# A change to a kernel

A Trainium2 kernel in raw Bass. Each change is traced through the code before it is run; then its result is given, and at the end why.

## The inputs

From the reference program:

~~~python
D_MODEL = 1024
BATCH = 1
SEQ = 256
DEPTH = 1
HEAD_DIM = 64
N_MOBA_HEADS = 8
N_FOX_HEADS = 8
MOBA_WIDTH = N_MOBA_HEADS * HEAD_DIM
FOX_WIDTH = N_FOX_HEADS * HEAD_DIM
MOBA_BLOCK = 256
MOBA_TOPK = 3
Q_CHUNK = 128
ROPE_THETA = 500000.0
ROPE_DIM = HEAD_DIM // 4
D_FF = 11 * D_MODEL // 4
CONV_WIDTH = 3
NORM_EPS = 1e-6
N_BRANCH = 2
NEG_INF = -1e30
IN_SPLITS = (MOBA_WIDTH, MOBA_WIDTH, MOBA_WIDTH, FOX_WIDTH, FOX_WIDTH, FOX_WIDTH, N_FOX_HEADS, N_BRANCH * D_MODEL)
IN_COLS = sum(IN_SPLITS)
HG_HEADS = 4
HG_DK = 128
HG_DV = 128
HG_WIDTH = HG_HEADS * HG_DV
SA_HEADS = 4
SA_DH = 64
SA_WIDTH = SA_HEADS * SA_DH
MEM_HEADS = 4
MEM_DH = 64
MEM_WIDTH = MEM_HEADS * MEM_DH
MIX_WIDTH = HG_WIDTH + SA_WIDTH + MEM_WIDTH
IDX_HEADS = 8
IDX_DH = 64
TOPK_MAX = 256
N_MEM = 256
D_FF_2 = -(-8 * D_MODEL // (3 * 256)) * 256
CHUNK = 64
Q_BLOCK = 128
EPS = 1e-6
IN_WIDTH = sum(IN_SIZES)
f32 = jnp.float32
_drawn_inputs = setup_inputs
def setup_inputs(seed=0):
    out = dict(first_inputs(seed))
    for name, value in second_inputs(seed + 1).items():
        if name != "x":
            out[name + "_2"] = value
    return out
def setup_inputs(seed=0):
    import zlib
    import numpy as np
    out = dict(_drawn_inputs(seed))
    spreads = {}
    factors = {'attn_norm_g': 3.549,
     'b_gate': 2.778,
     'moba_q_norm_g': 8.0,
     'moba_k_norm_g': 8.0,
     'fox_q_norm_g': 7.358,
     'fox_k_norm_g': 8.0,
     'ffn_norm_g': 3.018,
     'ffn_conv_b': 3.978,
     'norm_mix_2': 3.853,
     'norm_mem_2': 26.456,
     'norm_ffn_2': 13.374,
     'hg_out_gain_2': 24.698,
     'sa_q_gain_2': 193.725,
     'sa_k_gain_2': 182.107,
     'mem_q_gain_2': 27.622,
     'mem_k_gain_2': 34.664}
    for name, (base, spread) in spreads.items():
        noise = np.random.default_rng([zlib.crc32(name.encode()), seed]).standard_normal(out[name].shape)
        drawn = base * np.exp(spread * noise) if base else spread * noise
        out[name] = __import__('jax').numpy.asarray(drawn.astype(out[name].dtype))
    for name, factor in factors.items():
        out[name] = (out[name] * factor).astype(out[name].dtype)
    return out
~~~

## The kernel

This version passes the check below. Parts that the changes do not touch are left out, as marked.

~~~python
import numpy as np
from contextlib import ExitStack
import concourse.bass as bass
from concourse import mybir
from concourse.alu_op_type import AluOpType as ALU
ACT = mybir.ActivationFunctionType
AX = mybir.AxisListType
F32 = mybir.dt.float32
F32R = mybir.dt.float32r
P = 128
D = 1024
S = 256
T = S // P
# ... lines 14 to 38 left out
C_HC = 0
C_HM = C_HC + 9 * P
C_HEND = C_HM + 8 * P
def constants():
    c, g = np.zeros((P, C_END), np.float32), np.zeros((P, C_HEND), np.float32)
# ... lines 44 to 49 left out
    g[:, C_HC:C_HC + P] = s > t
    for n in range(LEVELS):
# ... lines 52 to 54 left out
        g[:, C_HC + (n + 1) * P:C_HC + (n + 2) * P] = np.where(late, (s > mid) & (s <= t), (s > t) & (s <= mid))
        same = s // (2 * half) == t // (2 * half)
        g[:, C_HM + n * P:C_HM + (n + 1) * P] = same & late & (s <= mid)
    g[:, C_HC + 8 * P:C_HC + 9 * P] = s <= t
# ... lines 59 to 68 left out
def plan():
# ... lines 70 to 115 left out
    for n, c, w in (("hf", 512, 512), ("hq", 0, 512), ("hi", 1024, 512), ("iqb", 3072, 328), ("sviq", 2560, 512),
# ... lines 117 to 127 left out
        self.known, self.now, self.seen, self.sem, self.loop = known, {}, {}, sem, None
# ... lines 129 to 146 left out
    def at(self, family, step, i=0):
        return self.sem(family), self.value(family, step, i)
# ... lines 149 to 158 left out
def program(nc, dram, out, known):
    groups, chunks = plan()
    ctx = ExitStack()
    sems = {}
    def sem(name):
        if name not in sems:
            sems[name] = ctx.enter_context(nc.semaphore("s_" + name.replace(" ", "_")))
        return sems[name]
    cnt = Count(known, sem)
    done, at = cnt.mark, cnt.at
    with ctx:
        def sb(name, shape, dt=F32, where=ctx):
            return where.enter_context(nc.sbuf_tensor("b_" + name, shape, dt))
# ... lines 172 to 177 left out
        a0 = ExitStack()
        spare0, spare1 = [sb(f"spare{n}", [P, KT * S], where=a0) for n in range(2)]
        a0.close()
# ... lines 181 to 187 left out
        hgain = sb("hgain", [P, 8, DH])
        vec = sb("vec", [4 * FT, P])
        vT = sb("vT", [P, 4 * FT])
        bf = sb("bf", [P, 8])
        ss = sb("ss", [P, 16 + 2 * len(NORMS)])
        ms = sb("ms", [P, 16 + 2 * len(NORMS)])
        rs = sb("rs", [P, 16 + 2 * len(NORMS)])
        nt = sb("nt", [P, 16 + 2 * len(NORMS)])
        mx = sb("mx", [P, 24, T])
        nm = sb("nm", [P, 24, T])
        sm = sb("sm", [P, 24, T])
        rc = sb("rc", [P, 24, T])
        lf = sb("lf", [P, T, 8])
        lt = sb("lt", [P, 2, T, 8])
        c8 = sb("c8", [P, S])
        rp = sb("rp", [P, 4, T, 8, 8])
        og = sb("og", [P, P])
        a1 = ExitStack()
        qT = [sb(f"qT{n}", [P, 4, S], where=a1) for n in range(2)]
        kT = [sb(f"kT{n}", [P, 4, S], where=a1) for n in range(2)]
        va = [sb(f"v{n}", [P, T, 512], where=a1) for n in range(2)]
        gates = sb("gates", [P, T, 2 * D], where=a1)
        qraws = [sb(f"qraw{n}", [P, T, 512], where=a1) for n in range(2)]
        sq = sb("sq", [P, T, 512], where=a1)
        Sm = [sb(f"Sm{n}", [P, 384], where=a1) for n in range(2)]
        PT = [sb("PT", [P, 384], where=a1), rp.rearrange("p a t h d -> p (a t h d)")[:, 0:384]]
        pick = sb("pick", [P, 8, P], where=a1)
        raw_of = {"mk": qraws[1], "qa": qraws[0], "ka": qraws[1], "qb": qraws[0], "kb": qraws[1]}
        memx = gates[:, :, 0:D]
        memg = gates[:, 0, D:2 * D]
        a1.close()
        a2 = ExitStack()
        ahi = sb("ahi", [P, FT, S], F32R, where=a2)
        alo = sb("alo", [P, FT, S], F32R, where=a2)
        y = sb("y", [P, 4, S], where=a2)
        e = sb("e", [P, 4, S], where=a2)
# ... lines 224 to 230 stand in the diff
        hkT = sb("hkT", [P, 4, S], where=a3)
        dec = sb("dec", [P, 8, P], where=a3)
        qd, kd = sb("qd", [P, LEVELS, P], where=a3), sb("kd", [P, LEVELS, P], where=a3)
        masked = sb("masked", [P, 8, P], where=a3)
# ... lines 235 to 240 stand in the diff
        madd = sb("madd", [P, 384], where=a3)
# ... lines 242 to 247 stand in the diff
        rel = [spare0[:, 1024:1408], spare0[:, 1408:1792]]
        sco, work = spare1[:, 0:384], spare1[:, 384:768]
        ikk = spare1[:, 768:1024].rearrange("p (t n) -> p t n", t=T)
        itok = spare1[:, 1024:2048].rearrange("p (t n) -> p t n", t=T)
        Sn, PTn = [spare0[:, 0:512], spare0[:, 512:1024]], spare1[:, 1024:1536]
        flat = dec.rearrange("p l t -> p (l t)")
        So = [flat[:, 0:384], flat[:, 512:896]]
        PTo = kd.rearrange("p l t -> p (l t)")[:, 0:384]
        a3.close()
        acc = [[ctx.enter_context(nc.psum_tensor(f"acc{p}{t}", [P, 512], F32)) for t in range(T)] for p in range(2)]
        XX = ctx.enter_context(nc.psum_tensor("banks", [P, 4, 512], F32))
        X = [XX[:, n, :] for n in range(4)]
        ident = cst[:, C_ID:C_ID + P]
        lhs_of = {"h": (hhi, hlo), "o": (ohi, olo), "act": (ahi, alo)}
        def rstd(k, t=None):
            c = 16 + 2 * NORMS.index(k)
            return slice(c, c + 2) if t is None else slice(c + t, c + t + 1)
        def head(j):
            r, h = slice(64 * (j % 2), 64 * (j % 2) + 64), (j - 16) % 4
            if j < 20:
                return sqkT[r, h // 2, :], sqkT[r, 2 + h // 2, :], sv[:, :, h * DH:h * DH + DH], False
            return mqT[r, h // 2, :], mkT[r, h // 2, :], mv[:, :, h * DH:h * DH + DH], True
        def probs(j):
            return (So if j < 20 else Sn)[j % 2]
        def probsT(j):
            return PTo if j < 20 else PTn
        def pair_probs(g, i):
            return Sm[i][:, :] if g % 2 else xn[:, i, 0:384]
        def part_end(name, c):
            g = groups[name]
            return g["at"][min(g["part"] * (c + 1), len(g["at"])) - 1]
        def block_of(j):
            return 4 + (j - 16) // 2
        T_BANKS = {"mk": [0], "qa": [2, 3], "ka": [0, 1], "qb": [0, 1], "kb": [0, 1], "sqk": [2, 3], "mq": [0]}
        HEADS2 = [20, 21, 22, 23, 16, 17, 18, 19]
        def before(j, n):
# ... lines 284 to 303 left out
        MIDST = {1: [("turn", "qb")], 2: [("turn", "kb")], 3: [("decay sums", 0)], 7: [("sums", "bra0")]}
# ... lines 305 to 317 left out
        MIX2 = [("gemm", "hi", 0), ("exp", "k"), ("sums", "hq"),
                ("gemm", "hi", 1), ("exp", "q"), ("turn", "hk"), ("sums", "hi"),
                ("gemm", "iqb", 0), ("turn", "hq"), ("decay", 0),
                ("gemm", "iqb", 1), ("pairs", 0), ("decay", 1), ("sums", "iqb"),
                ("gemm", "sviq", 0), ("pairs", 1), ("decay", 2),
                ("gemm", "sviq", 1), ("hout", 0), ("pairs", 2), ("decay", 3), ("sums", "sviq"),
                ("gemm", "mq", 0), ("turn", "iq"), *[("index", h) for h in range(4)], ("pairs", 3), ("decay", 4),
                ("gemm", "mq", 1), *[("index", h) for h in range(4, 8)], ("hout", 1), ("masked", 0), ("sums", "mq"),
                ("gemm", "sqk", 0), ("pairs", 4), ("decay", 5), ("turn", "mq"), ("best", 0), ("best", 1),
                ("scores", 20), ("gemm", "sqk", 1), ("divide", 20), ("pairs", 5), ("probs", 20), ("decay", 6),
                ("scores", 21), ("divide", 21), ("best", 2), ("pv", 20), ("best", 3), ("sums", "sqk"),
                ("gemm", "hg", 0), ("probs", 21), ("hout", 2), ("pairs", 6), ("pv", 21), ("decay", 7),
                ("scores", 22), ("divide", 22), ("best", 4), ("best", 5), ("turn", "sqk"), ("scores", 23), ("divide", 23),
                ("gemm", "hg", 1), ("pairs", 7), ("probs", 22), ("pv", 22), ("probs", 23), ("pv", 23), ("hout", 3),
                ("sums", "hg"), ("best", 6), ("best", 7), ("chosen", 0), ("hgrn norm", 0), ("log", "g"), ("scores", 16),
                ("exp", "g"), ("gemm", "wo2_0", 0), ("gemm", "wo2_1", 0), ("divide", 16), ("hgrn norm", 1), ("probs", 16),
# ... lines 334 to 348 left out
        def _(pe):
# ... lines 350 to 353 left out
            def full(ins, bank, step, i=0):
                done(ins, f"bank{bank} full", step, i)
            def gemm(name, c=None, i=0, norm=None):
                g = groups[name]
                hi, lo = lhs_of[g["lhs"]]
                p, turn, cols = g["idx"] % 2, g["idx"] // 2, g["n"]
                lastc = (g["kt"] - 1) // CK
                for c in range(lastc + 1) if c is None else range(g["part"] * c, min(g["part"] * (c + 1), lastc + 1)):
# ... lines 362 to 364 left out
                    for t in range(T):
# ... lines 366 to 369 left out
                        for k in range(nk):
                            kk = g["k0"] + g["ks"][c] + k
                            a, b = hi[:, kk, t * P:(t + 1) * P], lo[:, kk, t * P:(t + 1) * P]
# ... lines 373 to 413 left out
            def pair_scores(g):
# ... lines 415 to 420 left out
                if g == 4:
                    pe.wait_ge(*at("bank0 free", "decay sums"))
# ... lines 423 to 496 left out
            def ffn(m):
# ... lines 498 to 502 left out
                def pair(i, last):
# ... lines 504 to 508 left out
                    else:
                        pe.wait_ge(*at("act split", f"{m}", 0))
# ... lines 511 to 519 left out
                for c in range(1, -(-FT // (CK * PART))):
                    if c < PAIRS:
                        pe.wait_ge(*at("act split", f"{m}", c))
# ... lines 523 to 538 left out
            for kind, n, *rest in MIX1:
# ... lines 540 to 548 left out
                elif kind == "decay sums":
                    pe.wait_ge(*at("log forget", "0"))
                    claim(0, "decay sums")
                    nc.tensor.matmul(X[0][0:8, 0:S], lf[:, 0, :], cst[:, C_T8:C_T8 + S], start=True, stop=False)
                    full(nc.tensor.matmul(X[0][0:8, P:S], lf[:, 1, :], cst[:, C_T8:C_T8 + P], start=False, stop=True),
                         0, "decay sums")
# ... lines 555 to 560 left out
            pe.wait_ge(*at("bank2 free", "pv 7"))
            gemm("brb0", 1)
            gemm("brb1", 1)
            def merged_T(c):
                for t in range(T):
                    bank = 2 * c + t
                    pe.wait_ge(*at("merged", f"{c} {t}"))
                    claim(bank, "mergedT")
                    for b in range(4):
                        mm = nc.tensor.transpose(X[bank][:, b * P:(b + 1) * P],
                                                 xn[:, t, c * CN + b * P:c * CN + (b + 1) * P], ident)
                    full(mm, bank, "mergedT")
            merged_T(0)
            pe.wait_ge(*at("bank1 free", "mergedT"))
            gemm("wo1_0", 0)
            merged_T(1)
            pe.wait_ge(*at("bank3 free", "mergedT"))
            gemm("wo1_0", 1)
            before_norm("ffn1", "wo1_1")
            ffn(1)
            def index(h):
                r = slice(64 * (h % 2), 64 * (h % 2) + 64)
                claim(h % 2, f"index {h}")
                q = iqT[r, h // 2, :]
                nc.tensor.matmul(X[h % 2][:, 0:S], q[:, P:S], ikT[r, :], start=True, stop=True)
                mm = nc.tensor.matmul(X[h % 2][:, S:S + P], q[:, 0:P], ikT[r, 0:P], start=True, stop=True)
                full(mm, h % 2, f"index {h}")
            def turn(name):
                src, banks, _ = TURN2[name]
                ready = {"hk": ("hgrn k", "0"), "hq": ("hgrn q", "0")}.get(name, ("heads ready", name))
                tok_T(src, f"{name}T", moved("sviq", 1) if name == "iq" else at(*ready), banks, 2 * len(banks))
                if name == "iq":
                    claim(2, "ikT")
                    for t in range(T):
                        mm = nc.tensor.transpose(X[2][:, t * P:(t + 1) * P], ikk[:, t, :], ident)
                    full(mm, 2, "ikT")
# ... lines 597 to 610 stand in the diff
                pe.wait_ge(*at("k decayed", f"{u}"))
                for b in range(2):
                    claim(2 + b, f"pairs {u}")
                    for c in range(4):
                        n, ts = 4 * b + c, slice(t * P, (t + 1) * P)
                        k, q = (kd[:, n, :], qd[:, n, :]) if n < LEVELS else (hkT[:, h, ts], hqT[:, h, ts])
                        mm = nc.tensor.matmul(X[2 + b][:, c * P:(c + 1) * P], k, q, start=True, stop=True)
                    full(mm, 2 + b, f"pairs {u}")
                if t == 1:
                    claim(0, f"cross {h}")
                    full(nc.tensor.matmul(X[0][:, 0:P], kx[:, :], qx[:, :], start=True, stop=True), 0, f"cross {h}")
            def hgrn_out(h):
                pe.wait_ge(*moved("hi", 1))
                pe.wait_ge(*at("weights summed", f"{2 * h + 1}"))
                pe.wait_ge(*at("bank0 free", f"cross {h}"))
                claim(1, f"hout {h}")
                v = vh[:, :, h * P:(h + 1) * P]
                nc.tensor.matmul(X[1][:, 0:P], AT[:, 0, :], v[:, 0, :], start=True, stop=True)
                nc.tensor.matmul(X[1][:, P:2 * P], AT[:, 1, :], v[:, 1, :], start=True, stop=False)
                full(nc.tensor.matmul(X[1][:, P:2 * P], AT[:, 2, :], v[:, 0, :], start=False, stop=True), 1, f"hout {h}")
            after_norm("x2", "hf", "hq")
            for kind, n, *rest in MIX2:
                if kind == "gemm":
                    if (n, rest[0]) == ("wo2_0", 0):
                        pe.wait_ge(*at("bank3 free", "pv 23"))
                    if (n, rest[0]) == ("wo2_0", 1):
                        for blk, bank in OUT_BANK.items():
                            pe.wait_ge(*at(f"bank{bank} free", f"out {blk}T"))
                    gemm(n, *rest)
                elif kind == "turn":
                    turn(n)
                elif kind == "index":
                    index(n)
                elif kind == "decay":
                    hgrn_decay(n)
                elif kind == "pairs":
# ... lines 647 to 655 left out
                elif kind == "out":
                    tok_T(xn, f"out {n}T", at("hgrn normed", "0"), [OUT_BANK[n]], 2, n)
# ... lines 658 to 701 left out
        def _(act):
            A = nc.scalar.activation
# ... lines 704 to 707 left out
            def hi_one(n, i=0):
# ... lines 709 to 712 left out
                A(whi[:, n % SPLIT, 0:c["nk"], 0:c["n"]], raw[:, n % RAW, 0:c["nk"], 0:c["n"]], ACT.Copy)\
                    .then_inc(sem("hi ready"), 1)
# ... lines 715 to 718 left out
            def guess(step, cols):
                act.wait_ge(*at("mean square", step))
                done(A(rs[:, cols], ms[:, cols], ACT.Ln), "log", step)
                act.wait_ge(*at("log", step))
                done(A(rs[:, cols], rs[:, cols], ACT.Exp, scale=-0.5), "guess", step)
            def norm_squares(k, src, ready, junk):
                for t in range(T):
# ... lines 726 to 728 left out
                    done(A(junk, src[:, t, :], ACT.Square, accum_out=ss[:, rstd(k, t)]), "squares", f"{k} {t}")
            def norm_hi(k, hi, b):
                for t in range(T):
                    act.wait_ge(*at(f"bank{2 * t + b} full", f"{k}T"))
                    done(A(hi[:, 4 * b:4 * b + 4, t * P:(t + 1) * P],
                           X[2 * t + b].rearrange("p (c t) -> p c t", t=P), ACT.Copy),
                         "feature hi", f"{k} {2 * t + b}")
            def scaled(dst, a, func, k, t):
                return A(dst, a, func, scale=rs[:, rstd(k, t)])
            def root_in(k):
                act.wait_ge(*at("newton", f"{k} c"))
            def norm(k, last, hi, name, gain_name):
                norm_hi(k, hi, 0)
                hi_to(groups[last]["last"] + 4 * PART)
                norm_squares(k, x, lambda t: moved(last, t), y.rearrange("p c t -> p (c t)"))
                norm_hi(k, hi, 1)
# ... lines 745 to 751 left out
            def heads_in(name, src, sqs, k, n=512):
# ... lines 753 to 755 left out
                for t in range(T):
                    a = sums(act, name, t)
                    scaled(src[:, t, 0:n], a[:, 0:n], ACT.Copy, k, t)
                    if name == "mkv":
                        scaled(mv[:, t, :], a[:, 256:512], ACT.Copy, k, t)
                    leave(scaled(sqs[:, t, 0:n], a[:, 0:n], ACT.Square, k, t), name, t)
            def turned(dst, step, banks):
                for n, b in enumerate(banks):
                    act.wait_ge(*at(f"bank{b} full", f"{step}T"))
                    done(A(dst[:, 2 * n:2 * n + 2, :], X[b].rearrange("p (c t) -> p c t", t=S), ACT.Copy),
                         f"bank{b} free", f"{step}T")
            def pair_exps(g):
                act.wait_ge(*at("max ready", f"{g}"))
                for i in range(2):
                    pr, j = pair_probs(g, i), 2 * g + i
                    for t, c0, n in ((1, 0, S), (0, S, P)):
                        ins = A(pr[:, c0:c0 + n], pr[:, c0:c0 + n], ACT.Exp, bias=nm[:, j, t:t + 1], scale=DH ** -0.5,
                                accum_out=sm[:, j, t:t + 1])
                done(ins, "exps ready", f"{g}")
            def pair_out(g):
                if g:
                    act.wait_ge(*at("bank2 full", f"pv {g - 1}"))
                for i in range(2):
                    act.wait_ge(*at(f"bank{2 + i} full", f"probs {g}"))
                    done(A(PT[i][:, 0:384], X[2 + i][:, 0:384], ACT.Copy), f"bank{2 + i} free", f"probs {g}")
            def pair_pv_out(g):
                act.wait_ge(*at("bank2 full", f"pv {g}"))
                done(A(ohi[:, g, :], X[2][:, 0:S], ACT.Copy), "out hi", f"{g}")
            def exps(j):
# ... lines 785 to 788 left out
                for t, c0, n in ((1, 0, S), (0, S, S if whole else P)):
                    src = X[b][:, c0:c0 + n] if whole else pr[:, c0:c0 + n]
                    ins = A(pr[:, c0:c0 + n], src, ACT.Exp, bias=nm[:, j, t:t + 1], scale=DH ** -0.5,
# ... lines 792 to 796 left out
            def probs_out(j):
# ... lines 798 to 802 left out
                done(A(probsT(j)[:, 0:n], X[2][:, 0:n], ACT.Copy), "bank2 free", f"probs {j}")
            def pv_out(j):
                o, blk = slice(64 * (j % 2), 64 * (j % 2) + 64), block_of(j)
                act.wait_ge(*at("bank3 full", f"pv {j}"))
                done(A(ohi[o, blk, :], X[3][o, 0:S], ACT.Copy), "out hi", f"{j}")
            def ffn(m):
                first = groups[f"g{m}_0"]["first"]
                def move(which, i=0, short=""):
                    name, n = f"{which}{m}{short or '_0'}", REST if short else CN
                    dst, base = (gtok, 0) if which == "g" else (utok, 2)
                    for t in range(T):
# ... lines 814 to 818 left out
                        leave(scaled(dst[:, t, 0:n], a[:, 0:n], ACT.Copy, f"ffn{m}", t), name, t, i)
                def gate_in(i=0, short=""):
                    v = cnt.value("act split", f"{m}{short}", i) - 1
                    if not isinstance(v, int) or v > 0:
                        act.wait_ge(sem("act split"), v)
                    for b in range(1 if short else 2):
                        act.wait_ge(*at(f"bank{b} full", f"g{m}{short}T", i))
                        blk = FT - 2 if short else 4 * i + 2 * b
                        if m == 1:
                            for c in range(2):
                                ins = A(y[:, 2 * b + c, :], X[b][:, c * S:(c + 1) * S], ACT.Identity,
# ... lines 830 to 832 left out
                        else:
                            done(A(y[:, 2 * b:2 * b + 2, :], X[b].rearrange("p (c t) -> p c t", t=S), ACT.Copy),
                                 f"bank{b} free", f"g{m}{short}T", i)
                def finish(i=0, short=""):
                    n = 2 if short else 4
                    act.wait_ge(*at(f"bank{0 if short else 1} free", f"g{m}{short}T", i))
                    done(A(lg[:, 0:n, :], y[:, 0:n, :], ACT.Abs), "gate abs", f"{m}{short}", i)
                    act.wait_ge(*at("gate abs", f"{m}{short}", i))
                    done(A(lg[:, 0:n, :], lg[:, 0:n, :], ACT.Exp, scale=-1.0), "gate exp", f"{m}{short}", i)
                    act.wait_ge(*at("gate exp", f"{m}{short}", i))
                    done(A(lg[:, 0:n, :], lg[:, 0:n, :], ACT.Ln, bias=1.0), "gate ln", f"{m}{short}", i)
                    act.wait_ge(*at("gate log", f"{m}{short}", i))
                    done(A(e[:, 0:n, :], e[:, 0:n, :], ACT.Exp), "gate sigmoid", f"{m}{short}", i)
                    act.wait_ge(*at("act ready", f"{m}{short}", i))
                    dst = ahi[:, FT - 2:FT, :] if short else ahi[:, bass.ds(4 * i, 4), :]
                    done(A(dst, y[:, 0:n, :], ACT.Copy), "act hi", f"{m}{short}", i)
# ... lines 849 to 872 left out
            def log_one_plus(name, buf):
                act.wait_ge(*moved(name, 1))
                done(A(buf[:, :, :], buf[:, :, :], ACT.Exp, scale=-1.0), "one plus exp", name)
                act.wait_ge(*at("one plus exp", name))
                done(A(buf[:, :, :], buf[:, :, :], ACT.Ln, bias=1.0), "one plus ln", name)
# ... lines 878 to 898 left out
            done(A(vT[:, :], X[0][:, 0:4 * FT], ACT.Copy), "bank0 free", "vecT")
            root_in("x1")
            where = {"mk": mkT, "qa": qT[0], "ka": kT[0], "qb": qT[1], "kb": kT[1]}
            for kind, n, *rest in MIX1:
# ... lines 903 to 906 left out
                elif kind == "decay sums":
                    act.wait_ge(*at("bank0 full", "decay sums"))
                    act.wait_ge(sem("decay rows cleared"), 1)
                    A(c8[0:8, :], X[0][0:8, 0:S], ACT.Copy, scale=-1.0)
                    done(A(c8[64:72, :], X[0][0:8, 0:S], ACT.Copy, scale=-1.0), "bank0 free", "decay sums")
# ... lines 912 to 914 left out
                elif kind == "sums" and n in ("va", "vb"):
                    for t in range(T):
                        a = sums(act, n, t)
                        leave(scaled(va[n == "vb"][:, t, :], a[:, :], ACT.Copy, "x1", t), n, t)
                elif kind == "sums" and n[:2] == "fg":
                    g = int(n[2:])
                    if g == 0:
                        act.wait_ge(*at("forget", "-|z|"))
                        done(A(lt[:, 0], lt[:, 0], ACT.Exp), "forget exp", "0")
                        act.wait_ge(*at("forget exp", "0"))
                        done(A(lt[:, 1], lt[:, 0], ACT.Ln, bias=1.0), "forget ln", "0")
# ... lines 926 to 928 left out
                    act.wait_ge(*(at("mix log", f"{g - 1}") if g else at("head squares", "kb")))
                    done(A(part, cols, ACT.Abs), "mix abs", f"{g}")
                    act.wait_ge(*at("mix abs", f"{g}"))
                    done(A(part, part, ACT.Exp, scale=-1.0), "mix exp", f"{g}")
                    act.wait_ge(*at("mix exp", f"{g}"))
                    done(A(part, part, ACT.Ln, bias=1.0), "mix ln", f"{g}")
                elif kind == "mix":
                    cols = gates[:, :, gate_cols(n)]
                    act.wait_ge(*at("mix log", f"{n}"))
                    done(A(cols, cols, ACT.Exp), "mix ready", f"{n}")
# ... lines 939 to 945 left out
            for b in range(4):
                act.wait_ge(*at(f"bank{b} full", "mergedT"))
                done(A(hhi[:, 4 * (b // 2):4 * (b // 2) + 4, b % 2 * P:(b % 2 + 1) * P],
                       X[b].rearrange("p (c t) -> p c t", t=P), ACT.Copy), "merged hi", f"{b}")
            hi_to(groups["wo1_1"]["last"])
            norm("ffn1", "wo1_1", ohi, None, "norm_mix_2")
            ffn(1)
            act.dma_start(hgc[:, :], dram["hgrn"]).then_inc(sem("hgrn table in"), 16)
            def group_in(name):
                if name in ("sqk", "mq"):
                    heads_in(name, tok[0], tok[1], "x2", groups[name]["n"])
                    guess(name, slice(0, T * groups[name]["n"] // DH))
                    return
                for t in range(T):
                    a = sums(act, name, t)
                    if name == "hf":
                        scaled(tok[1][:, t, :], a[:, :], ACT.Copy, "x2", t)
                        ins = scaled(vh[:, t, :], a[:, :], ACT.Abs, "x2", t)
                    elif name == "hq":
                        scaled(tok[0][:, t, :], a[:, :], ACT.Copy, "x2", t)
                        ins = scaled(abs_q[:, t, :], a[:, :], ACT.Abs, "x2", t)
                    elif name == "hg":
                        scaled(tok[0][:, t, :], a[:, :], ACT.Copy, "x2", t)
                        ins = scaled(tok[1][:, t, :], a[:, :], ACT.Abs, "x2", t)
                    elif name == "iqb":
                        scaled(itok[:, t, 256:512], a[:, 0:256], ACT.Copy, "x2", t)
                        scaled(ikk[:, t, 0:DH], a[:, 256:320], ACT.Copy, "x2", t)
                        scaled(ikk[:, t, DH:P], a[:, 256:320], ACT.Copy, "x2", t)
                        ins = scaled(iw[:, t, :], a[:, 320:328], ACT.Copy, "x2", t)
                    elif name == "sviq":
                        scaled(sv[:, t, :], a[:, 0:256], ACT.Copy, "x2", t)
                        ins = scaled(itok[:, t, 0:256], a[:, 256:512], ACT.Copy, "x2", t)
                    else:
                        if t == 0:
                            act.wait_ge(*at("log f", "0"))
                        ins = scaled(vh[:, t, :], a[:, :], ACT.Copy, "x2", t)
                    leave(ins, name, t)
                if name in ("hf", "hq", "hg"):
                    log_one_plus(name, {"hf": vh, "hq": abs_q, "hg": tok[1]}[name])
# ... lines 985 to 990 stand in the diff
                    act.wait_ge(*at("q decayed", f"{u - 1}"))
                    act.wait_ge(*at("k decayed", f"{u - 1}"))
                for b in range(2):
                    act.wait_ge(*at(f"bank{b} full", f"decay {u}"))
# ... lines 995 to 1000 stand in the diff
                elif kind == "sums":
                    group_in(n)
                elif kind == "exp":
                    exp_in(n)
                elif kind == "turn":
                    turned(TURN2[n][2], n, TURN2[n][1])
                    if n == "iq":
                        act.wait_ge(*at("bank2 full", "ikT"))
                        done(A(ikT[:, :], X[2][:, 0:S], ACT.Copy), "bank2 free", "ikT")
                elif kind == "index":
                    act.wait_ge(*at(f"bank{n % 2} full", f"index {n}"))
                    if n >= 2:
                        act.wait_ge(*at("index summed", f"{n - 2}"))
                    done(A(rel[n % 2], X[n % 2][:, 0:384], ACT.Relu, scale=IDX_SCALE), f"bank{n % 2} free", f"index {n}")
                elif kind == "decay":
                    decays(n)
                elif kind == "pairs" and n % 2 == 1:
                    h = n // 2
                    act.wait_ge(*at("bank0 full", f"cross {h}"))
                    if h:
                        act.wait_ge(*at("bank1 full", f"hout {h - 1}"))
                    done(A(AT[:, 2, :], X[0][:, 0:P], ACT.Copy), "bank0 free", f"cross {h}")
                elif kind == "scores":
                    exps(n)
                elif kind == "probs":
                    probs_out(n)
                elif kind == "pv":
                    pv_out(n)
                elif kind == "hgrn norm" and n == 0:
                    act.wait_ge(*at("bank1 free", "hout 3"))
                    act.wait_ge(*at("weights summed", "7"))
                    done(A(abs_q[:, :, :], xn[:, :, 0:512], ACT.Square), "hgrn squares", "0")
                    guess("hgrn", slice(0, T * 4))
                elif kind == "out":
                    b = OUT_BANK[n]
                    act.wait_ge(*at(f"bank{b} full", f"out {n}T"))
                    done(A(ohi[:, n:n + 2, :], X[b].rearrange("p (c t) -> p c t", t=S), ACT.Copy), "out2 hi", f"{n}")
# ... lines 1038 to 1041 left out
        def _(dve):
            V = nc.vector
            nxt = [0]
            def lo_one(n, i=0):
                c = chunks[n]
                dve.wait_ge(sem("hi ready"), n + 1 + PER * i)
                V.tensor_tensor(wlo[:, n % SPLIT, 0:c["nk"], 0:c["n"]], raw[:, n % RAW, 0:c["nk"], 0:c["n"]],
                                whi[:, n % SPLIT, 0:c["nk"], 0:c["n"]].bitcast(F32), ALU.subtract)\
# ... lines 1050 to 1069 left out
            def norm_lo(k, hi, lo, b):
                for t in range(T):
                    n = 2 * t + b
                    dve.wait_ge(*at("feature hi", f"{k} {n}"))
                    h = (slice(None), slice(4 * b, 4 * b + 4), slice(t * P, (t + 1) * P))
                    done(V.tensor_tensor(lo[h], X[n].rearrange("p (c t) -> p c t", t=P), hi[h].bitcast(F32),
                                         ALU.subtract), f"bank{n} free", f"{k}T")
# ... lines 1077 to 1090 left out
            def norm(k, first, last, hi, lo, gain_in):
                lo_to(groups[first]["last"] + 2 * PART)
                residual(first, k, gain_in)
                norm_lo(k, hi, lo, 0)
# ... lines 1095 to 1097 left out
                norm_lo(k, hi, lo, 1)
# ... lines 1099 to 1145 left out
            def pair_low(g):
                dve.wait_ge(*at("out hi", f"{g}"))
                done(V.tensor_tensor(olo[:, g, :], X[2][:, 0:S], ohi[:, g, :].bitcast(F32), ALU.subtract),
# ... lines 1149 to 1177 left out
            def pv_low(j):
                o, blk = slice(64 * (j % 2), 64 * (j % 2) + 64), block_of(j)
                dve.wait_ge(*at("out hi", f"{j}"))
                done(V.tensor_tensor(olo[o, blk, :], X[3][o, 0:S], ohi[o, blk, :].bitcast(F32), ALU.subtract),
                     "bank3 free", f"pv {j}")
            def ffn(m):
# ... lines 1184 to 1200 left out
                def finish(i=0, short=""):
# ... lines 1202 to 1204 left out
                    done(V.scalar_tensor_tensor(e[:, 0:n, :], y[:, 0:n, :], 0.0, lg[:, 0:n, :], ALU.min,
                                                ALU.subtract), "gate log", step, i)
                    dve.wait_ge(*at("gate log", step, i))
# ... lines 1208 to 1215 left out
                    dve.wait_ge(*at("act hi", step, i))
                    blks = slice(FT - 2, FT) if short else bass.ds(4 * i, 4)
                    done(V.tensor_tensor(alo[:, blks, :], y[:, 0:n, :], ahi[:, blks, :].bitcast(F32), ALU.subtract),
                         "act split", step, i)
# ... lines 1220 to 1259 left out
            for kind, n, *rest in MIX1:
# ... lines 1261 to 1265 left out
                elif kind == "sums" and n == "fg0":
# ... lines 1267 to 1279 left out
                    done(V.scalar_tensor_tensor(lf[:, :, :], lf[:, :, :], 0.0, lt[:, 1], ALU.min, ALU.subtract),
                         "log forget", "0")
# ... lines 1282 to 1287 left out
                elif kind == "mix":
                    cols = gates[:, :, gate_cols(n)]
                    dve.wait_ge(*at("mix ln", f"{n}"))
                    done(V.scalar_tensor_tensor(cols, cols, 0.0, sq[:, :, 0:cols.shape[2]], ALU.min, ALU.subtract),
                         "mix log", f"{n}")
# ... lines 1293 to 1295 left out
                    if c == 0:
                        dve.wait_ge(*at("bank3 full", "probs 6"))
                    for t in range(T):
                        a = sums(dve, n, t)
                        leave(V.tensor_tensor(xn[:, t, c * CN:(c + 1) * CN], a[:, :], gates[:, t, c * CN:(c + 1) * CN],
                                              ALU.mult), n, t)
                elif kind == "scores":
                    pair_max(n)
                elif kind == "divide":
                    pair_divide(n)
                elif kind == "pv":
                    pair_low(n)
            for c in range(2):
                lo_to(groups[f"brb{c}"]["last"] + 3 * PART)
                dve.wait_ge(*mixed((c + 3) * CN))
                for t in range(T):
                    a = sums(dve, f"brb{c}", t)
                    g = gates[:, t, D + c * CN:D + (c + 1) * CN]
                    leave(V.tensor_tensor(g, a[:, :], g, ALU.mult), f"brb{c}", t)
                    dve.wait_ge(*moved(f"brb{c}", t))
                    if c == 0 and t == 0:
                        dve.wait_ge(*moved("bra1", 1))
                    cols = xn[:, t, c * CN:(c + 1) * CN]
                    done(V.tensor_tensor(cols, cols, g, ALU.add), "merged", f"{c} {t}")
            for b in range(4):
                dve.wait_ge(*at("merged hi", f"{b}"))
                h = (slice(None), slice(4 * (b // 2), 4 * (b // 2) + 4), slice(b % 2 * P, (b % 2 + 1) * P))
                done(V.tensor_tensor(hlo[h], X[b].rearrange("p (c t) -> p c t", t=P), hhi[h].bitcast(F32),
                                     ALU.subtract), f"bank{b} free", "mergedT")
            norm("ffn1", "wo1_0", "wo1_1", ohi, olo, gain_at(2))
            ffn(1)
            halves = ((1, slice(0, S)), (0, slice(S, S + P)))
            def log_sigmoid(name):
                z, buf, dst, step = {"hf": (tok[1], vh, logf, ("log f", "0")), "hq": (tok[0], abs_q, abs_q, ("hgrn arg", "q")),
                                     "hg": (tok[0], tok[1], tok[1], ("hgrn arg", "g"))}[name]
                dve.wait_ge(*at("one plus ln", name))
                done(V.scalar_tensor_tensor(dst[:, :, :], z[:, :, :], 0.0, buf[:, :, :], ALU.min, ALU.subtract), *step)
# ... lines 1333 to 1338 stand in the diff
                    if h == 0:
                        ins = V.tensor_scalar(sco[:, c], rel[0][:, c], iw[:, t, h:h + 1], None, ALU.mult)
                    else:
                        if t == 1:
                            dve.wait_ge(*at("index summed", f"{h - 1}"))
                        ins = V.scalar_tensor_tensor(sco[:, c], rel[h % 2][:, c], iw[:, t, h:h + 1], sco[:, c],
                                                     ALU.mult, ALU.add)
                done(ins, "index summed", f"{h}")
            def best(r):
                for t, c in halves:
                    src = sco if r == 0 else work
                    if r:
                        dve.wait_ge(*at("struck out", f"{r - 1} {t}"))
                    done(V.max(mx8[:, t, :], src[:, c]), "eight found", f"{r} {t}")
                for t, c in halves:
                    src = sco if r == 0 else work
                    dve.wait_ge(*at("eight found", f"{r} {t}"))
                    done(V.match_replace(work[:, c], mx8[:, t, :], src[:, c], FLOOR), "struck out", f"{r} {t}")
            def chosen():
                for t, c in halves:
                    dve.wait_ge(*at("struck out", f"{TOPK // 8 - 1} {t}"))
                done(V.tensor_scalar(madd[:, :], work, -2e38, BIG, ALU.is_lt, ALU.mult), "chosen", "0")
                dve.wait_ge(*at("chosen", "0"))
                done(V.scalar_tensor_tensor(madd[:, :], madd[:, :], -BIG, cst[:, C_CM:C_CM + 3 * P], ALU.add,
                                            ALU.add), "chosen", "1")
                dve.wait_ge(*at("chosen", "1"))
            def q_decayed(u):
                h, t = u // 2, u % 2
                dve.wait_ge(*at("bank1 free", f"decay {u}"))
                if u:
                    dve.wait_ge(*at("bank3 full", f"pairs {u - 1}"))
                q = hqT[:, h, t * P:(t + 1) * P]
                ins = V.tensor_tensor(qd[:, :, :], dec[:, 1 - t:8 - t, :],
                                      q.unsqueeze(1).to_broadcast([P, LEVELS, P]), ALU.mult)
                if t == 1:
                    if h:
                        dve.wait_ge(*at("bank0 full", f"cross {h - 1}"))
                    ins = V.tensor_tensor(qx[:, :], dec[:, 7, :], q, ALU.mult)
                done(ins, "q decayed", f"{u}")
            def weights(u):
                h, t = u // 2, u % 2
                dve.wait_ge(*(at("weights summed", f"{u - 1}") if u else at("hgrn q", "0")))
                for b in range(2):
                    dve.wait_ge(*at(f"bank{2 + b} full", f"pairs {u}"))
                    done(V.tensor_tensor(masked[:, 4 * b:4 * b + 4, :], X[2 + b].rearrange("p (l s) -> p l s", s=P),
                                         hgc[:, C_HM + b * 512:C_HM + (b + 1) * 512].rearrange("p (l s) -> p l s", s=P),
                                         ALU.mult), f"bank{2 + b} free", f"pairs {u}")
                dve.wait_ge(*at("bank3 free", f"pairs {u}"))
                if h:
                    dve.wait_ge(*at("bank1 full", f"hout {h - 1}"))
                done(V.tensor_reduce(AT[:, t, :], masked.rearrange("p l s -> p s l"), AX.X, ALU.add),
                     "weights summed", f"{u}")
            def hgrn_norm(n):
                view = xn[:, :, 0:512].rearrange("p t (h d) -> p t h d", d=P)
                if n == 0:
                    dve.wait_ge(*at("hgrn squares", "0"))
                    done(V.tensor_reduce(ss[:, 0:8].rearrange("p (t h) -> p t h", t=T),
                                         abs_q.rearrange("p t (h d) -> p t h d", d=P), AX.X, ALU.add),
                         "head squares", "hgrn")
                    dve.wait_ge(*at("head squares", "hgrn"))
                    done(V.tensor_scalar(ms[:, 0:8], ss[:, 0:8], 1.0 / P, EPS, ALU.mult, ALU.add), "mean square", "hgrn")
                else:
                    root("hgrn", slice(0, 8))
                    r = rs[:, 0:8].rearrange("p (t h) -> p t h", t=T).unsqueeze(3).to_broadcast([P, T, 4, P])
                    done(V.tensor_tensor(view, view, r, ALU.mult), "heads scaled", "hgrn")
                    dve.wait_ge(*at("heads scaled", "hgrn"))
                    done(V.tensor_tensor(xn[:, :, 0:512], xn[:, :, 0:512], tok[0][:, :, :], ALU.mult),
                         "hgrn normed", "0")
            log_sigmoid("hf")
            for kind, n, *rest in MIX2:
                if kind == "gemm":
                    lo_to(min(part_end(n, *rest) + 3 * PART, MIX2_LOW[0] - 1))
                elif kind == "log":
                    log_sigmoid("hg")
                elif kind == "sums":
                    if n == "hq":
                        log_sigmoid(n)
                    elif n == "sqk":
                        head_norm("sqk", tok[0], tok[1], 8, [(0, 4, hgain[:, 4, :]), (4, 8, hgain[:, 5, :])])
                    elif n == "mq":
                        head_norm("mq", tok[0], tok[1], 4, [(0, 4, hgain[:, 6, :])])
                elif kind == "exp" and n == "q":
                    dve.wait_ge(*at("sigmoid", "q"))
                    done(V.tensor_tensor(tok[0][:, :, :], tok[0][:, :, :], abs_q[:, :, :], ALU.mult), "hgrn q", "0")
                elif kind == "exp" and n == "g":
                    dve.wait_ge(*at("sigmoid", "g"))
                    done(V.tensor_tensor(tok[0][:, :, :], tok[0][:, :, :], tok[1][:, :, :], ALU.mult), "hgrn gate", "0")
                    dve.wait_ge(*at("hgrn gate", "0"))
                    view = tok[0].rearrange("p t (h d) -> p t h d", d=P)
                    done(V.tensor_tensor(view, view, og[:, :].unsqueeze(1).unsqueeze(1).to_broadcast([P, T, 4, P]),
                                         ALU.mult), "hgrn gate", "1")
                    dve.wait_ge(*at("hgrn gate", "1"))
                elif kind == "index":
                    index(n)
                elif kind == "masked":
                    dve.wait_ge(*at("index summed", "7"))
                    done(V.tensor_tensor(sco, sco, cst[:, C_CM:C_CM + 3 * P], ALU.add), "index masked", "0")
                    dve.wait_ge(*at("index masked", "0"))
                elif kind == "best":
                    best(n)
                elif kind == "chosen":
                    chosen()
                elif kind == "decay":
                    q_decayed(n)
                elif kind == "pairs":
                    weights(n)
                elif kind == "hout":
                    dve.wait_ge(*at("bank1 full", f"hout {n}"))
                    done(V.tensor_copy(xn[:, :, n * P:(n + 1) * P], X[1][:, 0:2 * P].rearrange("p (t d) -> p t d", d=P)),
                         "bank1 free", f"hout {n}")
                elif kind == "scores":
                    attn_max(n)
                elif kind == "divide":
                    divide(n)
                elif kind == "pv":
                    pv_low(n)
                elif kind == "hgrn norm":
                    hgrn_norm(n)
                elif kind == "out":
                    dve.wait_ge(*at("out2 hi", f"{n}"))
                    h = (slice(None), slice(n, n + 2), slice(None))
                    b = OUT_BANK[n]
                    done(V.tensor_tensor(olo[h], X[b].rearrange("p (c t) -> p c t", t=S), ohi[h].bitcast(F32),
                                         ALU.subtract), f"bank{b} free", f"out {n}T")
# ... lines 1463 to 1467 left out
        def _(pool):
            G = nc.gpsimd
            def rope(name):
# ... lines 1471 to 1482 left out
                G.tensor_tensor(x1, rp[:, 0], rp[:, 1], ALU.subtract)
                done(G.tensor_tensor(x2, rp[:, 2], rp[:, 3], ALU.add), "heads roped", name)
            G.memset(c8[:, :], 0.0).then_inc(sem("decay rows cleared"), 1)
# ... lines 1486 to 1489 left out
            for kind, n, *rest in MIX2:
                if kind == "gemm" and part_end(n, *rest) + 3 * PART >= low:
                    for low in range(low, part_end(n, *rest) + 3 * PART + 1):
# ... lines 1493 to 1495 left out
                        pool.wait_ge(sem("hi ready"), low + 1)
                        G.tensor_tensor(wlo[:, low % SPLIT, 0:c["nk"], 0:c["n"]], raw[:, low % RAW, 0:c["nk"], 0:c["n"]],
                                        whi[:, low % SPLIT, 0:c["nk"], 0:c["n"]].bitcast(F32), ALU.subtract)\
                            .then_inc(sem("lo ready"), 1)
                    low = part_end(n, *rest) + 3 * PART + 1
                elif kind == "decay":
                    u = n
                    h, t = u // 2, u % 2
                    pool.wait_ge(*at("bank1 free", f"decay {u}"))
# ... lines 1505 to 1515 left out
SHAPES = {
# ... lines 1517 to 1523 left out
    "w_ffn_in_2": (1, D, 2 * DFF), "w_ffn_out_2": (1, DFF, D), "consts": (P, C_END), "hgrn": (P, C_HEND), "pick": (P, 8, P),
# ... lines 1525 to 1541 left out
~~~

## The check

Each version is built for the chip and then run in the instruction-level simulator with its race detector on. The run must end, and the outputs must be finite and agree with the reference within bounds. A version can fail by a data race, a semaphore race, a deadlock, NaN or inf, wrong values, a read of memory that it has not written, or a refusal by the build. The simulator fills memory that was never written with NaN and refuses most reads of bytes that still belong to an earlier tile. The race detector takes semaphore waits and drains, with what follows from them, as order. Queue order serves between TensorE's matmuls and transposes, except in the row-tile case below; on another engine it does not order a compute instruction's write after an earlier compute instruction's read, whatever the distance. It also counts as data races, when nothing orders them, two engines on one PSUM bank and 32-partition quadrant, reads included; two matmuls from different row tiles of one tiling mode into one bank and quadrant; and two Pool instructions in which different Q7 cores both read or both write the same 16 partitions, the cores being counted from each operand's start partition. A wait on an engine's compute instruction covers its earlier compute instructions. Most reads of SBUF or PSUM bytes last written under another tensor's name are refused, padding included.

## Change 1, to the kernel above

~~~diff
--- before.py
+++ after.py
@@ -224,7 +224,9 @@
         lg = sb("lg", [P, 4, S], where=a2)
         gtok, utok = xn[:, :, 0:CN], xn[:, :, CN:2 * CN]
         a2.close()
-        a3 = ExitStack()
+        a3, a4 = ExitStack(), ExitStack()
+        lflo = sb("lflo", [P, T, 512], F32R, where=a4)
+        a4.close()
         logf = sb("logf", [P, T, 512], where=a3)
         vh = sb("vh", [P, T, 512], where=a3)
         hqT = sb("hqT", [P, 4, S], where=a3)
@@ -235,6 +237,8 @@
         kx, qx = sb("kx", [P, P], where=a3), sb("qx", [P, P], where=a3)
         AT = sb("AT", [P, 3, P], where=a3)
         ikT = sb("ikT", [P, S], where=a3)
+        lfhi = sb("lfhi", [P, T, 512], F32R, where=a4)
+        a4.close()
         sqkT = sb("sqkT", [P, 4, S], where=a3)
         sv = sb("sv", [P, T, 256], where=a3)
         mqT = sb("mqT", [P, 2, S], where=a3)
@@ -242,6 +246,8 @@
         iw = sb("iw", [P, T, 8], where=a3)
         mx8 = sb("mx8", [P, T, 8], where=a3)
         tok = [sb("tokA", [P, T, 512], where=a3), sb("tokB", [P, T, 512], where=a3)]
+        hgr = sb("hgr", [P, C_HEND], F32R, where=a4)
+        a4.close()
         hgc = sb("hgc", [P, C_HEND], where=a3)
         abs_q = masked.rearrange("p l s -> p (l s)").rearrange("p (t n) -> p t n", t=T)
         iqT = spare0[:, 0:1024].rearrange("p (l t) -> p l t", t=S)
@@ -597,14 +603,16 @@
                     pe.wait_ge(*at("bank2 free", "ikT"))
             def hgrn_decay(u):
                 h, t = u // 2, u % 2
-                pe.wait_ge(*at("log f", "0"))
+                pe.wait_ge(*at("log f split", "0"))
                 if u == 0:
-                    pe.wait_ge(sem("hgrn table in"), 16)
+                    pe.wait_ge(*at("hgrn table", "0"))
                 for b in range(2):
                     claim(b, f"decay {u}")
                     c = C_HC + t * P + b * 512
-                    full(nc.tensor.matmul(X[b][:, :], logf[:, t, h * P:(h + 1) * P], hgc[:, c:c + 512],
-                                          start=True, stop=True), b, f"decay {u}")
+                    table = hgr[:, c:c + 512]
+                    nc.tensor.matmul(X[b][:, :], lfhi[:, t, h * P:(h + 1) * P], table, start=True, stop=False)
+                    full(nc.tensor.matmul(X[b][:, :], lflo[:, t, h * P:(h + 1) * P], table, start=False, stop=True),
+                         b, f"decay {u}")
             def hgrn_pairs(u):
                 h, t = u // 2, u % 2
                 pe.wait_ge(*at("q decayed", f"{u}"))
@@ -985,6 +993,8 @@
             def exp_in(n):
                 buf = {"k": tok[1], "q": abs_q, "g": tok[1]}[n]
                 act.wait_ge(*at("hgrn arg", n))
+                if n == "k":
+                    done(A(lfhi[:, :, :], logf[:, :, :], ACT.Copy), "log f hi", "0")
                 done(A(buf[:, :, :], buf[:, :, :], ACT.Exp), "hgrn k" if n == "k" else "sigmoid", "0" if n == "k" else n)
             def decays(u):
                 if u > 0:
@@ -995,6 +1005,8 @@
                     done(A(dec[:, 4 * b:4 * b + 4, :], X[b].rearrange("p (c t) -> p c t", t=P), ACT.Exp),
                          f"bank{b} free", f"decay {u}")
             group_in("hf")
+            act.wait_ge(sem("hgrn table in"), 16)
+            done(A(hgr[:, C_HC:C_HC + 9 * P], hgc[:, C_HC:C_HC + 9 * P], ACT.Copy), "hgrn table", "0")
             for kind, n, *rest in MIX2:
                 if kind == "gemm":
                     hi_to(part_end(n, *rest) + 3 * PART)
@@ -1333,6 +1345,9 @@
                 if name == "hf":
                     dve.wait_ge(*at("log f", "0"))
                     done(V.tensor_tensor(tok[1][:, :, :], logf[:, :, :], tok[1][:, :, :], ALU.subtract), "hgrn arg", "k")
+                    dve.wait_ge(*at("log f hi", "0"))
+                    done(V.tensor_tensor(lflo[:, :, :], logf[:, :, :], lfhi.bitcast(F32)[:, :, :], ALU.subtract),
+                         "log f split", "0")
             def index(h):
                 dve.wait_ge(*at(f"bank{h % 2} free", f"index {h}"))
                 for t, c in halves:
~~~

### Trace

1. The diff, hunk by hunk.
 - Allocation 1: a second stack `a4`. `lflo` [P,2,512] F32R is opened and closed just before `logf` of the same 4096 bytes a partition.
 - Allocation 2: `lfhi` [P,2,512] F32R is opened and closed before `sqkT` [P,4,256], also 4096 bytes.
 - Allocation 3: `hgr` [P,C_HEND] F32R is opened and closed before `hgc`, the same shape. C_HEND = 17*128 = 2176 columns.
 - PE `hgrn_decay`: waits on "log f split" and "hgrn table". Two F32R matmuls go into X[0] and X[1], start then stop.
 - ACT `exp_in("k")`: copies `logf` to `lfhi` and marks "log f hi".
 - ACT after `group_in("hf")`: waits for the DMA, copies 9*P columns of `hgc` to `hgr`, and marks "hgrn table".
 - DVE `log_sigmoid("hf")`: waits for "log f hi", then writes `lflo` and marks "log f split".

2. Space and aliasing. Each `a4` tensor is closed before an equal-sized `a3` tensor opens, so `lflo` lies on `logf`, `lfhi` on `sqkT` and `hgr` on `hgc`. There is no growth.

3. Does `lflo` over `logf` lose data? The instruction `V.tensor_tensor(lflo, logf, lfhi..., subtract)` reads and writes the same element positions. `tensor_tensor` has no 2-port mode by the Trainium skill's VectorE perf-mode page, so no half is written ahead. The other readers of `logf` are DVE's "hgrn arg" subtract and ACT's copy. ACT waits `at("hgrn arg", n)`, copies, and marks "log f hi"; DVE waits for that mark. Both reads precede the write through semaphores. PE no longer reads `logf`. Closed.

4. Does `lfhi` over `sqkT` clash? PE last reads `lfhi` in ("decay", 7). In MIX2 ("turn", "sqk") comes later, and ACT's `turned` waits on a PE transpose issued after those matmuls. DVE's read of `lfhi` precedes "log f split", on which PE waits. The bytes were formerly in the `a2` area (about 35 KiB in, inside `alo`). PE's last ffn gemm precedes the x2 norm that ACT has passed. Closed.

5. `hgr` over `hgc`: the copy covers columns 0 to 1151. The largest decay slice is c = 128 + 512 to 1152, inside it. DVE reads the masks at 1152 to 2175, still last written under `hgc`. Its order runs from the DMA to ACT's wait, "hgrn table", PE's wait, pairs 0, and then DVE's wait. The in-place ACT copy has equal input and output positions. Closed.

6. Legality and values. Both matmul operands are F32R, N is 512 (one bank), and the pair forms one accumulation group before `full`. ACT and DVE write the F32R tensors, as for `whi` and `wlo`. The table holds zeros and ones, and hi plus lo carries `logf`. No value fault is seen. `lfhi.bitcast(F32)[:, :, :]` is called on the tensor before slicing, where other lines slice first; nothing printed refuses it.

7. Does the new DVE wait close a cycle? DVE order: `log_sigmoid("hf")` now stops at `dve.wait_ge(*at("log f hi", "0"))` before the MIX2 loop, so before `lo_to(min(part_end(n, *rest) + 3 * PART, ...))` of ("gemm","hi",0). ACT order: `group_in("hf")`, the table copy, then the MIX2 loop. Its first entry ("gemm","hi",0) runs `hi_to(part_end(n, *rest) + 3 * PART)`. Only the second entry, ("exp","k"), makes the copy that marks "log f hi". Thus ACT must finish those hi conversions while DVE makes no lo part at all.

8. How far is that in parts? In ffn, `act split` c covers four feature blocks and the loop is `range(1, -(-FT // (CK * PART)))`, so CK*PART = 4 k-tiles. A 1024-deep group is two parts. ACT's norm did `hi_to(groups[last]["last"] + 4 * PART)`, which for x2 is hf and hq. The new target is the end of hi part 0 plus three, four parts beyond hq. DVE cannot have lo beyond what hi had produced by then, so at best lo ends at hq. PE likewise can consume at most hq, since each gemm needs lo.

9. The four parts need slots. `whi[:, n % SPLIT...]` can be overwritten only after PE has used the old chunk. `raw[:, n % RAW...]` can be refilled only after DVE's lo has read it. With DVE stopped at hq, ACT gets through only if both SPLIT and RAW are at least 4*PART. Their definitions are left out, so space is the evidence. One part of raw is 4*512*4 = 8192 bytes a partition; hi plus lo is 16384. Four of each need 32768 + 65536 = 98304 bytes.

10. What else is resident? The `a1` tensors sum to 8192 (`qT`) + 8192 (`kT`) + 8192 (`va`) + 16384 (`gates`) + 8192 + 4096 + 3072 + 1536 + 4096 = 61952. `hhi`, `hlo`, `ohi` and `olo` are 8 blocks of 256 columns each, 32768 together. `xn` and `x` take 8192 each. `hgain` 2048, `rp` 2048 and `c8` 1024 follow, then `cst`, `mkT`, `mv` and small ones. Without the last set this is 116224; with 98304 it is 214528, above the about 208 KiB that the Trainium skill's SBUF page gives as usable. The `h` and `o` sizes are inferred from indexing. On this sum at least one ring is shorter than four parts.

11. The cycle with a shorter ring. Take RAW = 3*PART: the fourth part beyond hq needs raw slots that hold hi part 0. DVE's `lo_one` must read those, and DVE waits for "log f hi", which ACT issues only after the fourth part. With SPLIT short, ACT waits for PE to consume hi part 0, PE waits for its lo, and DVE is stopped the same way. Before the change DVE ran past `log_sigmoid` into `lo_to` and broke the chain. Pool begins at `MIX2_LOW` chunks and its share of lo is later, since DVE's bound is `MIX2_LOW[0] - 1`.

12. Other places: the table copy waits for a DMA that ACT itself issued before `group_in("hf")`, so it closes. PE's wait on "log f split" at decay 0 lies after gemm iqb 0 and depends on the same DVE wait.

13. Weighing. Aliases, values and races close. The one fault is the DVE wait placed ahead of its lo work while ACT's matching copy is behind four parts of hi work. It depends on the unseen ring lengths, though the byte sum points to rings too short. The forecast is a deadlock among ACT, DVE and the weight ring near the start of MIX2; should the rings be long enough, the version would pass.

Verdict before the run: it deadlocks (chance of passing: 33 in 100).

### Result

The version deadlocked.

~~~text
DeadlockException: Deadlock detected!
simulate(): machine quiescent with 19 timeline(s) still parked — deadlock:
  core 0 I-2175: parked on SemWait { wait: SyncWait { sync_type: semaphore, id: 106, ant_name: Some("s_lo_ready"), wait_mode: sem_ge_imm, wait_value: Some(143), wait_reg: None }, receive_overhead_ns: 12 }
  core 0 I-4068: parked on SemWait { wait: SyncWait { sync_type: semaphore, id: 106, ant_name: Some("s_lo_ready"), wait_mode: sem_ge_imm, wait_value: Some(143), wait_reg: None }, receive_overhead_ns: 0 }
  core 0 I-5106: parked on SemWait { wait: SyncWait { sync_type: semaphore, id: 142, ant_name: Some("s_raw_2_in"), wait_mode: sem_ge_imm, wait_value: Some(592), wait_reg: None }, receive_overhead_ns: 4 }
  core 0 I-6483: parked on SemWait { wait: SyncWait { sync_type: semaphore, id: 180, ant_name: Some("s_log_f_hi"), wait_mode: sem_ge_imm, wait_value: Some(1), wait_reg: None }, receive_overhead_ns: 7 }
[cut]
~~~

## Trying a fix

Steps 7 to 11 found this fault. The parked wait on `s_log_f_hi` for 1 is DVE's in `log_sigmoid("hf")`; the two on `s_lo_ready` for 143 starve behind it, and `s_raw_2_in` for 592 is likely ACT's conversion wait. The message is cut. The split belongs at DVE's ("exp", "k").

~~~diff
--- before.py
+++ after.py
@@ -1346,7 +1346,4 @@
                     dve.wait_ge(*at("log f", "0"))
                     done(V.tensor_tensor(tok[1][:, :, :], logf[:, :, :], tok[1][:, :, :], ALU.subtract), "hgrn arg", "k")
-                    dve.wait_ge(*at("log f hi", "0"))
-                    done(V.tensor_tensor(lflo[:, :, :], logf[:, :, :], lfhi.bitcast(F32)[:, :, :], ALU.subtract),
-                         "log f split", "0")
             def index(h):
                 dve.wait_ge(*at(f"bank{h % 2} free", f"index {h}"))
@@ -1433,4 +1430,8 @@
                     elif n == "mq":
                         head_norm("mq", tok[0], tok[1], 4, [(0, 4, hgain[:, 6, :])])
+                elif kind == "exp" and n == "k":
+                    dve.wait_ge(*at("log f hi", "0"))
+                    done(V.tensor_tensor(lflo[:, :, :], logf[:, :, :], lfhi.bitcast(F32)[:, :, :], ALU.subtract),
+                         "log f split", "0")
                 elif kind == "exp" and n == "q":
                     dve.wait_ge(*at("sigmoid", "q"))
~~~

DVE now makes the lo parts of ("gemm", "hi", 0) before it waits for "log f hi", and its bound matches ACT's `hi_to` there, so ACT can reach the copy. PE needs "log f split" only at ("decay", 0), later in MIX2. Counts of marks and space stay as they were. The remaining risk is a fault that the deadlock hid: a Pool use of `logf` in left-out lines, or a clash over the shared bytes. Chance of passing: 86 in 100.

The patched version passed the check.

The run confirms that the deadlock is gone with the split at DVE's `("exp", "k")`; the patched version was not run on a chip. It cures the fault and gives up only the earlier place of the subtract. Ahead of ACT's loop, the copy would be another place, untested. The forecast's "only at" is wrong: every `hgrn_decay` waits for "log f split". Its matching bounds guess that the left-out `MIX2_LOW[0] - 1` does not cap DVE.

## Why change 1 failed

The rule comes from the code: a wait may not stand, on its own engine, ahead of work that its signal depends on. Before the change, `log_sigmoid("hf")` waited only for ACT's "one plus ln", which ACT marks before the MIX2 prefetch, and for DVE's own "log f", so DVE went on to `lo_to` and the ring slots came free. A chip would hang too, since the Trainium skill's hang page names unsatisfiable semaphore waits as a cause; not run.

The trace in hindsight. Step 7 decided it, with steps 8 to 11 carrying it to the raw ring. The sums in step 10 recount.

Steps 8 to 11 rest on left-out lines: how far lo had run, `SPLIT`, `RAW` and the loader. The margin of about 1,700 bytes also rests on inferred `h` and `o` sizes. The deadlock, and the pass once the wait was moved, bear out that a ring is too short for four parts. The build's success settles step 6's doubt over `lfhi.bitcast(F32)[:, :, :]`. The patched version keeps the aliases of steps 2 to 5 and passes, so those closings held.

To carry over. When a new cross-engine wait is placed before a loop in which that engine also frees ring slots, list what the signalling engine must finish first, and check whether that prefetch needs slots the waiting engine has yet to free.
